# A change to a kernel

A Trainium2 kernel in raw Bass. Each change is traced through the code before it is run; then its result is given, and at the end why.

## The inputs

From the reference program:

~~~python
D_MODEL = 1024
BATCH = 1
SEQ = 256
DEPTH = 2
CHUNK = 64
N_MIXERS = 3
ALPHA = (2.0 * DEPTH) ** 0.25
BETA = (8.0 * DEPTH) ** -0.25
LN_EPS = 1e-5
RMS_EPS = 1e-6
SC_WIDTH = 3
MLA_HEADS = 8
QK_NOPE = 128
QK_ROPE = 64
V_HEAD = 128
Q_LORA = 3 * D_MODEL // 8
KV_LORA = D_MODEL // 4
ROPE_THETA = 10000.0
Q_BLOCK = 128
CONF_WIDTH = 31
D_FF = 4 * D_MODEL
N_A = len(range(0, DEPTH, N_MIXERS))
N_B = len(range(1, DEPTH, N_MIXERS))
N_C = len(range(2, DEPTH, N_MIXERS))
N_A_LAYERS = DEPTH // 2
N_B_LAYERS = DEPTH - N_A_LAYERS
EPS = 1e-6
D_RNN = D_MODEL
RG_HEADS = 4
RG_BLOCK = D_RNN // RG_HEADS
CONV_W = 4
RG_C = 8.0
HEAD_DIM = 128
N_HEADS = D_MODEL // HEAD_DIM
D_ATT = N_HEADS * HEAD_DIM
MOBA_BLOCK = 256
MOBA_TOPK = 3
Q_CHUNK = 16
NEG_INF = -1e30
_drawn_inputs = setup_inputs
def setup_inputs(seed=0):
    out = dict(first_inputs(seed))
    for name, value in second_inputs(seed + 1).items():
        if name != "x":
            out[name + "_2"] = value
    return out
def setup_inputs(seed=0):
    import zlib
    import numpy as np
    out = dict(_drawn_inputs(seed))
    spreads = {}
    factors = {'mla_g_q': 8.0,
     'mla_g_kv': 8.0,
     'mla_w_uk': 2.856,
     'norm_g_2': 8.0,
     'rg_conv_b_2': 7.553,
     'rg_b_a_2': 8.0,
     'rg_b_x_2': 8.0,
     'kv_norm_g_2': 8.0,
     'kv_mod_b_2': 8.0,
     'final_norm_g_2': 2.82}
    for name, (base, spread) in spreads.items():
        noise = np.random.default_rng([zlib.crc32(name.encode()), seed]).standard_normal(out[name].shape)
        drawn = base * np.exp(spread * noise) if base else spread * noise
        out[name] = jnp.asarray(drawn.astype(out[name].dtype))
    for name, factor in factors.items():
        out[name] = (out[name] * factor).astype(out[name].dtype)
    return out
~~~

## The kernel

This version passes the check below. Parts that the changes do not touch are left out, as marked.

~~~python
from contextlib import ExitStack
import concourse.bass as bass
import numpy as np
from concourse import mybir
F32 = mybir.dt.float32
F32R = mybir.dt.float32r
ALU = mybir.AluOpType
ACT = mybir.ActivationFunctionType
AXX = mybir.AxisListType.X
P = 128
SEQ, D, D_FF = 256, 1024, 4096
TB = SEQ // P
KT = D // P
# ... lines 14 to 16 left out
QT, CT = Q_LORA // P, KV_LORA // P
RG_C = 8.0
ALPHA = 4.0 ** 0.25
LN_EPS, RMS_EPS = 1e-5, 1e-6
NEG_INF = -1e30
GT = 2
FFG = D_FF // (GT * P)
MXG = D // (GT * P)
SCMODS = 2
NMOD = 2 * FFG
PIECE = 2048
RAW = 3
RING = 6
# ... lines 30 to 33 left out
FILL = 3
GROUPS = {"sc": MXG, "ff0": FFG, "mla": MXG, "ff1": FFG, "rg": MXG, "mo": MXG}
# ... lines 36 to 38 left out
    def add(phase, kind, n, cols=PIECE):
# ... lines 40 to 88 left out
    return phase in ("ff0", "ff1") and (kind == "up" and g >= 2 or kind == "down" and g == FFG - 1)
# ... lines 90 to 100 left out
def unit_table():
# ... lines 102 to 118 left out
    t.extend([("mla", "k", 0), ("mla", "k", 1), ("mla", "tq", 1), ("mla", "kpe"), ("mla", "k", 2), ("mla", "k", 3)])
    attention("mla", ("qn", "qp"))
    t.extend(("ff1", g) for g in range(FFG))
    t.extend([("gate", 0, 0), ("rg", "u", 0), ("rg", "u", 1), ("gate", 0, 1)])
    t.extend(("rg", kind, g) for g in range(MXG) for kind in "axg")
# ... lines 124 to 132 stand in the diff
def down_table():
    t = []
    for phase, groups in GROUPS.items():
        t.extend((phase, g, b) for g in range(groups - TAIL[phase]) for b in range(TB))
        t.extend((phase, g, b) for b in range(TB) for g in range(groups - TAIL[phase], groups))
    return t
DN = {key: n for n, key in enumerate(down_table())}
def last_unit(phase, kind, n):
    if kind == "up":
        return (phase, n)
    if phase == "mla" and kind == "q":
        return ("mla", "qp", n)
# ... lines 145 to 151 stand in the diff
    "relu": {"ff0": FFG, "ff1": FFG},
    "hidden_high": HIDDEN,
    "hidden_low": {p: n - FILL * (p in ("ff0", "ff1")) for p, n in HIDDEN.items()},
    "token_hidden": {"ff0": FILL, "ff1": FILL},
    "turned": {"ff0": FILL, "ff1": FILL},
# ... lines 157 to 163 stand in the diff
    "staged_0": {p: TB for p in SCALED},
    "staged_1": {p: TB for p in SCALED},
    "queries_staged": {"rs2": TB},
    "queries_high": {"rs2": 2 * TB + 1},
    "queries_low": {"rs2": 2 * TB + 1},
# ... lines 169 to 173 left out
def nth(signal, phase, i=0):
    count = 0
    if signal == "rstd_ready":
        phase, i = {"ln3": ("ln3", 2 * i), "rs1": ("ln3", 2 * i + 1)}.get(phase, (phase, i))
    for p, n in SIGNALS[signal].items():
        if p == phase:
            return count + i + 1
        count += n
    raise KeyError((signal, phase))
# ... lines 183 to 192 left out
def build(nc, weights, x_in, cols_in, consts_in, rows_in, out):
    with ExitStack() as ctx:
        def sb(name, shape, dt=F32):
            return ctx.enter_context(nc.sbuf_tensor(name, shape, dt))
        raw = sb("raw", [P, RAW, PIECE])
        w_high = sb("w_high", [P, RING, PIECE], F32R)
        w_low = sb("w_low", [P, RING, PIECE], F32R)
        x = sb("x", [P, TB, D])
        z = sb("z", [P, TB, D])
        xT_h = sb("xT_h", [P, KT, SEQ], F32R)
        xT_l = sb("xT_l", [P, KT, SEQ], F32R)
        stage = sb("stage", [P, 2, 512])
        rows = sb("rows", [P, 2, D])
        consts = sb("consts", [P, 2 * P + 2 * SEQ])
        ones = sb("ones", [P, P])
        cols = sb("cols", [P, NCOL])
        modcol = sb("modcol", [P, 2 * NMOD])
        buf_a = sb("buf_a", [P, 2, 512])
        buf_b = sb("buf_b", [P, 2, 512])
        hT_h = sb("hT_h", [P, HRING * GT, SEQ], F32R)
# ... lines 213 to 219 stand in the diff
        kT_f, area_f = flat(kT), flat(area)
        c_row, c_half = kT_f[:, 1024:], area_f[:, 1024:]
        stats = small[:, 0:48].rearrange("p (b n) -> p b n", b=2 * TB)
        mv = small[:, 48:56].rearrange("p (b n) -> p b n", b=2 * TB)
        ve = small[:, 56:60]
        rstd = small[:, 60:64]
# ... lines 226 to 231 stand in the diff
        def col(name, n=0):
            return cols[:, COL[name] + n:COL[name] + n + 1]
        def colrange(name, n=KT, start=0):
            return cols[:, COL[name] + start:COL[name] + start + n]
        def mcol(name, n):
# ... lines 237 to 239 left out
        Y = [[ctx.enter_context(nc.psum_tensor(f"Y{b}{h}", [P, 512], F32)) for h in range(2)] for b in range(TB)]
        bank = [ctx.enter_context(nc.psum_tensor(f"bank{n}", [P, 512], F32)) for n in range(PBANKS)]
        modulation = {"rs1": (lambda kt: A0[:, kt:kt + 1], lambda kt: mcol("shift0", kt)),
                      "rs2kv": (lambda kt: AK[:, kt:kt + 1], lambda kt: mcol("kv_shift", kt)),
                      "rs2": (lambda kt: A1[:, kt:kt + 1], lambda kt: mcol("shift1", kt))}
        def tok(b):
            return slice(b * P, (b + 1) * P)
        def sem(name):
            return ctx.enter_context(nc.semaphore(name))
        raw_in = [sem(f"raw_in{n}") for n in range(RAW)]
        half_high, half_low = sem("half_high"), sem("half_low")
        w_high_ready = sem("w_high_ready")
        raw_done = sem("raw_done")
        product = sem("product")
        transposed = sem("transposed")
        summed = sem("summed")
        evacuated = [sem(f"evacuated{n}") for n in range(PBANKS)]
        latent = sem("latent")
        c_in, c_tanh, mod_ready = sem("c_in"), sem("c_tanh"), sem("mod_ready")
        S = {name: sem(name) for name in SIGNALS}
        relu, hidden_high, hidden_low = S["relu"], S["hidden_high"], S["hidden_low"]
        x_in_done = [sem(f"x_in_done{b}") for b in range(TB)]
        part_in = [sem(f"part_in{n}") for n in range(3)]
        ident_in_done, consts_in_done, cols_in_done = sem("ident_in_done"), sem("consts_in_done"), sem("cols_in_done")
        gain_in, shift_in, key_turn_in = sem("gain_in"), sem("shift_in"), sem("key_turn_in")
        ones_ready, lam_exp_in, lam_exp = sem("ones_ready"), sem("lam_exp_in"), sem("lam_exp")
        prm_ready, diag_ready = sem("prm_ready"), sem("diag_ready")
        kpe_ready, lora_ready, lora_high, lora_low, rope_ready = sem("kpe_ready"), sem("lora_ready"), sem("lora_high"), sem("lora_low"), sem("rope_ready")
        u_ready, conv_ready, uc_high, uc_low = sem("u_ready"), sem("conv_ready"), sem("uc_high"), sem("uc_low")
        gate_tanh, decay_ready, ratio_ready, root_ready = sem("gate_tanh"), sem("decay_ready"), sem("ratio_ready"), sem("root_ready")
# ... lines 270 to 278 stand in the diff
            return Y[g // 2][g % 2]
        def await_evacuated(eng, *key):
            eng.wait_ge(evacuated[UN[key] % PBANKS], UN[key] // PBANKS + 1)
        def evacuates(*key):
# ... lines 283 to 285 left out
        def await_piece_used(eng, n):
            phase, kind, i = PIECES[n][0]
            if kind == "down":
                eng.wait_ge(summed, DN[phase, i, TB - 1] + 1)
# ... lines 290 to 315 left out
        def _(sp):
            def load_row(slot, which, semaphore):
                sp.dma_start(rows[:, slot, :], rows_in[which, :].partition_broadcast(P)).then_inc(semaphore, 16)
            for b in range(TB):
                sp.dma_start(x[:, b, :], x_in[b * P:(b + 1) * P, :]).then_inc(x_in_done[b], 16)
                if b == 0:
                    sp.dma_start(ident, consts_in[:, 0:P]).then_inc(ident_in_done, 16)
            half = PIECE // 2
            first, second = (weights[n * P * PIECE:(n + 1) * P * PIECE].rearrange("(p n) -> p n", p=P) for n in range(2))
            sp.dma_start(raw[:, 0, 0:512], first[:, 0:512]).then_inc(part_in[0], 16)
            sp.dma_start(raw[:, 0, 512:half], first[:, 512:half]).then_inc(part_in[1], 16)
            sp.dma_start(raw[:, 0, half:], first[:, half:]).then_inc(raw_in[0], 16)
            sp.dma_start(raw[:, 1, 0:half], second[:, 0:half]).then_inc(part_in[2], 16)
            sp.dma_start(raw[:, 1, half:], second[:, half:]).then_inc(raw_in[1], 16)
            start = 0
            for s, (kind, n) in enumerate(STREAM):
                if s >= RAW:
                    sp.wait_ge(raw_done, s - RAW + 1)
                src = weights[start:start + P * WIDTH[s]].rearrange("(p n) -> p n", p=P)
                if s >= 2:
                    sp.dma_start(raw[:, s % RAW, 0:WIDTH[s]], src).then_inc(raw_in[s % RAW], 16)
                start += P * WIDTH[s]
                if s == 2:
                    sp.dma_start(cols[:, :], cols_in).then_inc(cols_in_done, 16)
                    sp.dma_start(c_row, rows_in[9, :].partition_broadcast(P)).then_inc(c_in, 16)
                if s == RAW:
                    sp.dma_start(consts[:, P:], consts_in[:, P:2 * P + 2 * SEQ]).then_inc(consts_in_done, 16)
                key = PIECES[n][0] if kind == "w" else None
                which = {("sc", "down", 0): 0, ("ff0", "up", 8): 1, ("ff1", "up", 0): 2, ("ff1", "up", 8): 3}.get(key)
                if key == ("mla", "uk", 0):
                    await_evacuated(sp, "ff0", FFG - 1)
                    sp.dma_start(buf_a[:, 1, 2 * P:], consts_in[:, 2 * P + 2 * SEQ:]).then_inc(key_turn_in, 16)
                if which is not None:
                    if which in (1, 3):
                        sp.wait_ge(S["x_ready"], nth("x_ready", f"ln{which - 1}", 2 * TB - 1))
                    if which == 2:
                        await_product(sp, "mla", "S", HEADS - 1)
                        sp.dma_start(c_row, rows_in[9, :].partition_broadcast(P)).then_inc(c_in, 16)
                    load_row(0, 2 * which, gain_in)
# ... lines 355 to 365 stand in the diff
            mm = nc.tensor.matmul
            issued = [0, 0]
            def open_unit(*key):
                u = UN[key]
# ... lines 370 to 372 left out
            def in_order(*key):
                assert UN[key] == issued[0], (key, UNITS[issued[0]])
                issued[0] += 1
            def await_piece(n):
                pe.wait_ge(raw_done, AT["w", n] + 1)
            def await_xT(phase, b, q):
                pe.wait_ge(S["xT_low"], nth("xT_low", phase, 2 * b + q))
            def up_tile(dst, n, tile, kts, xh, xl, fresh=None):
                for kt in range(kts):
# ... lines 382 to 387 left out
                    high, low = w_high[:, n % RING, c:c + P], w_low[:, n % RING, c:c + P]
# ... lines 389 to 403 left out
            def up_block(dst, n, b, fresh, part=range(KT)):
                await_piece(n)
                o = dst[:, b * SEQ:(b + 1) * SEQ]
                high, low = (w[:, n % RING, :].rearrange("p (t k c) -> p t k c", t=GT, k=KT) for w in (w_high, w_low))
# ... lines 408 to 414 left out
            def turn(phase, g):
                pe.wait_ge(S["token_hidden"], nth("token_hidden", phase, g))
# ... lines 417 to 421 left out
            def token_major(dst, n, kts, width, c0, stride, b, xh, xl, first, final, fresh=None):
                for kt in range(kts):
                    if fresh and kt % 4 == 0:
                        await_xT(fresh, b, kt // 4)
                    c = kt * stride + c0
                    high, low = w_high[:, n % RING, c:c + width], w_low[:, n % RING, c:c + width]
                    mm(dst, xh[:, kt, tok(b)], high, start=first and kt == 0, stop=False)
                    mm(dst, xh[:, kt, tok(b)], low, start=False, stop=False)
                    last = mm(dst, xl[:, kt, tok(b)], high, start=False, stop=final and kt == kts - 1)
                return last
            def across(n, key, kts, width, c0=0, stride=None, xh=xT_h, xl=xT_l, blocks=range(TB)):
                dst = open_unit(*key)
                await_piece(n)
                for i, b in enumerate(blocks):
                    last = token_major(dst[:, i * width:(i + 1) * width], n, kts, width, c0, stride or width, b, xh, xl, True, True)
                in_order(*key)
                last.then_inc(product, 1)
            def down(phase, g, b, th=hT_h, tl=hT_l):
# ... lines 440 to 445 stand in the diff
                        await_evacuated(pe, phase, g)
                    else:
                        pe.wait_ge(hidden_low, nth("hidden_low", phase, g - FILL * (phase in ("ff0", "ff1"))))
                else:
                    for h in (GT * g, GT * g + 1) if phase == "mla" else ():
                        await_evacuated(pe, phase, "O", h)
                    if phase == "mo":
                        pe.wait_ge(S["o_low"], nth("o_low", phase, GT * g + GT - 1))
                    th, tl, t0 = head_tiles(phase, GT * g)
# ... lines 455 to 467 stand in the diff
                    for g in range(GROUPS[phase] - TAIL[phase], GROUPS[phase]):
                        if early and b and g == GROUPS[phase] - 1:
                            early()
                        down(phase, g, b, th, tl)
            def transposes(name, src, signal=None, blocks=range(TB), z_name=None):
                for b in blocks:
                    for q in range(2):
                        if signal:
                            pe.wait_ge(S[signal], nth(signal, name, 2 * b + q))
                        if z_name:
                            pe.wait_ge(S["z_ready"], nth("z_ready", z_name, 2 * b + q))
                        for i in range(4):
                            kt = 4 * q + i
                            last = nc.tensor.transpose(Y[b][q][:, i * P:(i + 1) * P], src[:, b, kt * P:(kt + 1) * P], ident)
                        last.then_inc(transposed, 1)
            def feed_forward(phase, fresh, early=None):
                first = [open_unit(phase, g) for g in range(FILL)]
# ... lines 485 to 488 left out
                for g in range(FILL):
                    in_order(phase, g)
                    up_block(first[g], PI[phase, "up", g], 1, fresh).then_inc(product, 1)
# ... lines 492 to 500 left out
            def gate_row(layer, n):
# ... lines 502 to 505 left out
                mm(dst[:, :], ones[:, :], diag[:, n * 512:(n + 1) * 512], start=True, stop=True).then_inc(product, 1)
# ... lines 507 to 522 left out
            def values(phase, heads, between=lambda: None):
                v = z if phase == "mla" else area_v
                for h in heads:
                    dst = open_unit(phase, "PT", h)
                    pe.wait_ge(S["probs"], nth("probs", phase, TB * h + 1))
# ... lines 528 to 534 left out
                for h in heads:
# ... lines 536 to 540 left out
                    mm(dst[:, P:SEQ], v[:, 1, h * P:(h + 1) * P], pT[:, SEQ:SEQ + P], start=False, stop=True).then_inc(product, 1)
# ... lines 542 to 658 left out
            up_block(inputs[0], PI["rg", "u", 0], 1, "rs1").then_inc(product, 1)
# ... lines 660 to 662 left out
            up_block(inputs[1], PI["rg", "u", 1], 1, "rs1", quarter[1]).then_inc(product, 1)
# ... lines 664 to 702 left out
            def project_moba(g):
                for kind in "qg":
                    n, dst = PI["mo", kind, g], open_unit("mo", kind, g)
                    await_piece(n)
                    for tile in range(GT):
                        for kt in range(KT):
# ... lines 709 to 712 left out
                            high, low = w_high[:, n % RING, c:c + P], w_low[:, n % RING, c:c + P]
                            mm(o, high, xh[:, kt, :], start=kt == 0, stop=False)
                            mm(o, high, xl[:, kt, :], start=False, stop=False)
                            last = mm(o, low, xh[:, kt, :], start=False, stop=kt == KT - 1)
                    in_order("mo", kind, g)
                    last.then_inc(product, 1)
            def await_q_moba(g):
                await_evacuated(pe, "mo", "q", g)
                if g == 0:
                    for b, n in ((0, 1), (1, 0), (1, 1)):
                        await_evacuated(pe, "mo", "v", b, n)
# ... lines 724 to 742 stand in the diff
            chain = [0]
            def link(instruction):
                chain[0] += 1
                instruction.then_inc(pool_chain, 1)
                pool.wait_ge(pool_chain, chain[0])
            nc.gpsimd.memset(ones[:, :], 1.0).then_inc(ones_ready, 1)
            link(nc.gpsimd.memset(minus_half, -0.5))
            def roots(*names, blocks=range(TB)):
                for b, name in [(b, name) for b in blocks for name in names]:
                    if name in SQUARES:
                        pool.wait_ge(S["squares"], nth("squares", name, 2 * b + 1))
                        link(nc.gpsimd.tensor_scalar(ve[:, b:b + 1], ssum[:, 2 * b:2 * b + 1], ssum[:, 2 * b + 1:2 * b + 2],
                                                     RMS_EPS * D, ALU.add, ALU.add))
                        nc.gpsimd.tensor_tensor(rstd[:, b:b + 1], ve[:, b:b + 1], minus_half[:, 0:1], ALU.pow)\
                            .then_inc(S["rstd_ready"], 1)
                    else:
                        pool.wait_ge(S["var_ready"], nth("var_ready", name, b))
                        root(slice(b, b + 1), mv[:, b, 1:2], LN_EPS)
            def root(n, src, epsilon):
                link(nc.gpsimd.tensor_scalar(ve[:, n], src, 1.0, epsilon, ALU.mult, ALU.add))
                nc.gpsimd.tensor_tensor(rstd[:, n], ve[:, n], minus_half[:, 0:n.stop - n.start], ALU.pow)\
                    .then_inc(S["rstd_ready"], 1)
# ... lines 765 to 771 left out
            roots("ln0")
            roots("ln1")
            for b in range(TB):
                for i in range(2):
                    n = TB * i + b
                    pool.wait_ge(S["var_ready"], nth("var_ready", "latent", 2 * b + i))
                    root(slice(n, n + 1), msq[:, n:n + 1], RMS_EPS)
            roots("ln2")
            roots("ln3", "rs1", blocks=[0])
            pool.wait_ge(mod_ready, 1)
            diagonals(0, 0)
            roots("ln3", blocks=[1])
            diagonals(0, 1)
            roots("rs1", blocks=[1])
            roots("rs2")
# ... lines 787 to 796 stand in the diff
            def split_ahead(key, ahead=AHEAD):
                while done[0] < len(PIECES) and done[0] <= PI[key] + ahead:
                    n = done[0]
                    s = AT["w", n]
                    if n == 1:
                        part_high(2, 1, 0, PIECE // 2)
                    act.wait_ge(raw_in[s % RAW], 16 * (s // RAW + 1))
                    if n >= RING:
                        await_piece_used(act, n - RING)
                    start = PIECE // 2 if n <= 1 else 0
                    nc.scalar.copy(w_high[:, n % RING, start:COLS[n]], raw[:, s % RAW, start:COLS[n]]).then_inc(w_high_ready, 1)
                    done[0] += 1
            def hidden_high_of(phase, g):
# ... lines 810 to 812 left out
                elif g >= back:
                    act.wait_ge(summed, DN[phase, g - back, TB - 1] + 1)
                t0 = hslot(phase, g)
                src = buf_b[:, g % 2, :].rearrange("p (t s) -> p t s", t=GT)
                nc.scalar.copy(hT_h[:, t0:t0 + GT, :], src).then_inc(hidden_high, 1)
            def turned_high(phase, g):
                act.wait_ge(S["turned"], nth("turned", phase, g))
                src = bank_of(phase, g)[:, :].rearrange("p (t s) -> p t s", t=GT)
                nc.scalar.copy(hT_h[:, hslot(phase, g):hslot(phase, g) + GT, :], src).then_inc(hidden_high, 1)
            def norm_transposed(name, blocks=range(TB)):
                for b in blocks:
                    for q in range(2):
                        await_transposed(act, name, b, q)
                        src = Y[b][q][:, :].rearrange("p (t s) -> p t s", t=4)
                        nc.scalar.copy(xT_h[:, 4 * q:4 * q + 4, tok(b)], src).then_inc(S["xT_high"], 1)
            def rms_squares(name, source, b):
                for h in range(2):
                    cut = slice(h * 512, (h + 1) * 512)
                    act.wait_ge(S["x_ready"], nth("x_ready", source, 2 * b + h))
                    squared = rows[:, 0, cut] if (name, b) == ("rs3", 0) else z[:, b, cut]
                    nc.scalar.activation(squared, x[:, b, cut], ACT.Square, accum_out=ssum[:, 2 * b + h:2 * b + h + 1])\
                        .then_inc(S["squares"], 1)
            def rms_scale(name, b):
                act.wait_ge(S["rstd_ready"], nth("rstd_ready", name, b))
                for h in range(2):
                    cut = slice(h * 512, (h + 1) * 512)
                    nc.scalar.mul(z[:, b, cut], x[:, b, cut], rstd[:, b:b + 1]).then_inc(S["z_ready"], 1)
            def scaled_transposed(name, b, gain, shift, between=lambda: None):
# ... lines 841 to 848 left out
                for q in range(2):
                    act.wait_ge(S[f"staged_{q}"], nth(f"staged_{q}", name, b))
# ... lines 851 to 854 left out
            def scaled_alone(name, b, gain, shift):
                for q in range(2):
# ... lines 857 to 861 left out
                    act.wait_ge(S[f"staged_{q}"], nth(f"staged_{q}", name, b))
                    nc.scalar.copy(xT_h[:, 4 * q:4 * q + 4, tok(b)], stage[:, q, :].rearrange("p (t s) -> p t s", t=4))\
                        .then_inc(S["xT_high"], 1)
            def queries_high(b):
                gain, shift = modulation["rs2"]
                act.wait_ge(S["xT_low"], nth("xT_low", "rs2kv", 2 * TB - 1))
# ... lines 868 to 872 left out
                nc.scalar.copy(hT_h[:, 0:4, tok(b)], stage[:, b, :].rearrange("p (t s) -> p t s", t=4)).then_inc(S["queries_high"], 1)
                act.wait_ge(S["queries_staged"], b + 1)
                nc.scalar.copy(hT_h[:, 4:6, tok(b)], buf_a[:, b, 0:2 * P].rearrange("p (t s) -> p t s", t=2)).then_inc(S["queries_high"], 1)
            def feed_forward(phase):
                for g in range(FFG):
# ... lines 878 to 880 left out
                    if g >= 2:
                        if g - 2 < FILL:
                            act.wait_ge(S["token_hidden"], nth("token_hidden", phase, g - 2))
# ... lines 884 to 909 left out
            def outputs_high(phase, heads):
                for h in heads:
# ... lines 912 to 915 left out
                    th, _, t = head_tiles(phase, h)
# ... lines 917 to 951 left out
            def latent_high(kind, b):
                await_evacuated(act, "mla", kind, b)
                t0, kts, src = (QT, CT, buf_b[:, 1, b * CT * P:(b + 1) * CT * P]) if kind == "tkv" else (0, QT, stage[:, b, 0:QT * P])
# ... lines 955 to 1034 left out
            for i in range(MXG):
# ... lines 1036 to 1046 left out
                nc.scalar.activation(area_f[:, 1536:2048], stage[:, 0, :], ACT.Square).then_inc(square_ready, 1)
# ... lines 1048 to 1057 left out
                nc.scalar.activation(thg, bank_of("rg", "g", i)[:, :], ACT.Tanh, scale=0.5).then_inc(gate_tanh, 1)
# ... lines 1059 to 1088 left out
            for g in range(MXG + 1):
# ... lines 1090 to 1093 left out
                if g < MXG:
                    split_ahead(("mo", "q", g))
                    await_product(act, "mo", "q", g)
                    if g == 0:
                        act.wait_ge(S["x_ready"], nth("x_ready", "rg", 2 * TB - 1))
                    t0 = GT * (g % 2)
                    nc.scalar.mul(q_all[:, t0:t0 + GT, :], bank_of("mo", "q", g)[:, :].rearrange("p (t s) -> p t s", t=2),
# ... lines 1101 to 1105 left out
                    nc.scalar.activation(stage[:, :, SEQ:], bank_of("mo", "g", g)[:, :].rearrange("p (t s) -> p t s", t=2),
                                         ACT.Tanh, scale=0.5).then_inc(gate_tanh, 1)
                else:
                    for n in range(2):
                        await_product(act, "gate", 1, n)
                        nc.scalar.copy(z[:, 1, n * 512:(n + 1) * 512], bank_of("gate", 1, n)[:, :]).then_inc(evacuates("gate", 1, n), 1)
                if g:
                    transposed_high("mo", heads)
                    outputs_high("mo", heads)
# ... lines 1115 to 1122 stand in the diff
            chain = [0]
            done = [0]
            tt, ts, stt = nc.vector.tensor_tensor, nc.vector.tensor_scalar, nc.vector.scalar_tensor_tensor
            def link(instruction):
                chain[0] += 1
                instruction.then_inc(dve_chain, 1)
                dve.wait_ge(dve_chain, chain[0])
            def f32(ap):
                return ap.bitcast(F32)
            def part_low(part, n, a, b):
                dve.wait_ge(half_high, part + 1)
                tt(w_low[:, n, a:b], raw[:, n, a:b], f32(w_high[:, n, a:b]), ALU.subtract).then_inc(half_low, 1)
            def split_ahead(key, ahead=AHEAD, mods=0):
                stop = AT["w", min(PI[key] + ahead, len(PIECES) - 1)] + mods
                assert all(kind == "mod" for kind, _ in STREAM[stop - mods + 1:stop + 1])
                while done[0] <= stop:
# ... lines 1139 to 1148 left out
                    else:
                        dve.wait_ge(raw_in[s % RAW], 16 * (s // RAW + 1))
                        for t in range(2):
                            part = slot[:, t * D:(t + 1) * D]
                            last = stt(out=part, in0=part, scalar=0.5, in1=c_row, op0=ALU.mult, op1=ALU.mult,
                                       accum_out=modcol[:, 2 * n + t:2 * n + t + 1])
                        last.then_inc(raw_done, 1)
                    done[0] += 1
            def hidden_low_of(phase, g):
                dve.wait_ge(hidden_high, nth("hidden_high", phase, g))
                t0 = hslot(phase, g)
                src = buf_b[:, g % 2, :].rearrange("p (t s) -> p t s", t=GT)
                tt(hT_l[:, t0:t0 + GT, :], src, f32(hT_h[:, t0:t0 + GT, :]), ALU.subtract).then_inc(hidden_low, 1)
            def marked(instruction):
                chain[0] += 1
                instruction.then_inc(dve_chain, 1)
                return chain[0]
            def await_rstd(name, b):
                dve.wait_ge(S["rstd_ready"], nth("rstd_ready", name, b))
            def turned_low(phase, g):
                dve.wait_ge(hidden_high, nth("hidden_high", phase, g))
                t0 = hslot(phase, g)
                src = bank_of(phase, g)[:, :].rearrange("p (t s) -> p t s", t=GT)
                tt(hT_l[:, t0:t0 + GT, :], src, f32(hT_h[:, t0:t0 + GT, :]), ALU.subtract).then_inc(evacuates(phase, g), 1)
            def layer_norm_sums(name, phase, b):
                dve.wait_ge(summed, DN[phase, GROUPS[phase] - 1, b] + 1)
                residual = [marked(stt(out=Y[b][h][:, :], in0=x[:, b, h * 512:(h + 1) * 512], scalar=ALPHA,
                                       in1=Y[b][h][:, :], op0=ALU.mult, op1=ALU.add)) for h in range(2)]
                for h in range(2):
                    dve.wait_ge(dve_chain, residual[h])
# ... lines 1179 to 1181 left out
                dve.wait_ge(S["var_ready"], nth("var_ready", name, b))
            def layer_norm_apply(name, b, between=lambda: None):
                n = int(name[2])
                dve.wait_ge(gain_in, 16 * (n + 1))
                centred = [marked(stt(out=Y[b][h][:, :], in0=Y[b][h][:, :], scalar=mv[:, b, 0:1],
                                      in1=rows[:, 0, h * 512:(h + 1) * 512], op0=ALU.subtract, op1=ALU.mult)) for h in range(2)]
                dve.wait_ge(shift_in, 16 * (n + 1))
                between()
                await_rstd(name, b)
                for h in range(2):
                    dve.wait_ge(dve_chain, centred[h])
                    stt(out=x[:, b, h * 512:(h + 1) * 512], in0=Y[b][h][:, :], scalar=rstd[:, b:b + 1],
                        in1=rows[:, 1, h * 512:(h + 1) * 512], op0=ALU.mult, op1=ALU.add).then_inc(S["x_ready"], 1)
            def gated_residual(phase, layer, b):
# ... lines 1196 to 1215 stand in the diff
                   f32(xT_h[:, 4 * q:4 * q + 4, tok(b)]), ALU.subtract).then_inc(S["xT_low"], 1)
            def split_transposed(name, b, gain, shift):
                await_transposed(dve, name, b, 1)
                for i in range(4):
                    last = ts(stage[:, 1, i * P:(i + 1) * P], Y[b][1][:, i * P:(i + 1) * P], gain(4 + i), shift(4 + i),
# ... lines 1221 to 1224 left out
                dve.wait_ge(S["xT_low"], nth("xT_low", name, 2 * b + 1))
            def low_transposed(name, b):
                for q in range(2):
                    dve.wait_ge(S["xT_high"], nth("xT_high", name, 2 * b + q))
                    tt(xT_l[:, 4 * q:4 * q + 4, tok(b)], Y[b][q][:, :].rearrange("p (t s) -> p t s", t=4),
                       f32(xT_h[:, 4 * q:4 * q + 4, tok(b)]), ALU.subtract).then_inc(S["xT_low"], 1)
            def modulation_parameters():
                tt(modcol[:, :], modcol[:, :], colrange("mod_b", 2 * NMOD), ALU.add).then_inc(mod_ready, 1)
# ... lines 1233 to 1236 left out
                ts(prm[:, 0:3, :], prm[:, 0:3, :], float(D) ** 0.5, None, ALU.mult).then_inc(prm_ready, 1)
# ... lines 1238 to 1252 left out
            def feed_forward(phase):
                for g in range(FFG):
                    if g == 0 or g >= FILL:
                        split_ahead((phase, "up", g), AHEAD if g else AHEAD - 1)
                    dve.wait_ge(relu, nth("relu", phase, g))
                    if 2 <= g < FILL + 2:
                        dve.wait_ge(S["turned"], nth("turned", phase, g - 2))
# ... lines 1260 to 1270 left out
            def softmax(phase, heads):
# ... lines 1272 to 1281 left out
                for h in heads:
# ... lines 1283 to 1285 left out
                    for b in range(TB):
                        p = buf_a[:, h % 2, b * SEQ:b * SEQ + (b + 1) * P]
                        ts(p, p, rinv[:, c + b:c + b + 1], None, ALU.mult).then_inc(S["probs"], 1)
            def outputs_low(phase, heads):
# ... lines 1290 to 1293 left out
                for h in heads:
                    th, tl, t = head_tiles(phase, h)
                    dve.wait_ge(S["o_high"], nth("o_high", phase, h))
# ... lines 1297 to 1299 left out
                    else:
                        tt(tl[:, t, :], stage[:, h % 2, 0:SEQ], f32(th[:, t, :]), ALU.subtract).then_inc(S["o_low"], 1)
# ... lines 1302 to 1372 left out
            def latent_gained(i, b):
                kts, gain, unit = (QT, "g_q", ("mla", "tq", b)) if i else (CT, "g_kv", ("mla", "tkv", b))
# ... lines 1375 to 1379 left out
            def latent_low(i, b):
                dve.wait_ge(lora_high, 2 * b + i + 1)
                t0, kts, src = (0, QT, stage[:, b, 0:QT * P]) if i else (QT, CT, buf_b[:, 1, b * CT * P:(b + 1) * CT * P])
# ... lines 1383 to 1467 left out
            def convolved_low(g):
                dve.wait_ge(uc_high, g + 1)
                tt(hT_l[:, 4:6, :], kT[:, 2 * (g % 2):2 * (g % 2) + 2, :], f32(hT_h[:, 4:6, :]), ALU.subtract).then_inc(uc_low, 1)
# ... lines 1471 to 1475 left out
            for i in range(MXG):
# ... lines 1477 to 1485 left out
                stt(out=ratio, in0=area_f[:, 1536:2048], scalar=1.0, in1=th_l, op0=ALU.add, op1=ALU.mult).then_inc(ratio_ready, 1)
# ... lines 1487 to 1489 left out
                stt(out=th_x, in0=th_x, scalar=1.0, in1=uc, op0=ALU.add, op1=ALU.mult).then_inc(gated_ready, 1)
# ... lines 1491 to 1503 left out
                stt(out=buf_b[:, i % 2, :], in0=hs, scalar=0.5, in1=sg, op0=ALU.mult, op1=ALU.mult).then_inc(rg_hidden, 1)
# ... lines 1505 to 1534 left out
            tt(xT_l[:, 6:8, :].rearrange("p t (b s) -> p t b s", b=TB), buf_a[:, :, 2 * P:].rearrange("p b (t s) -> p t b s", t=2),
               f32(xT_h[:, 6:8, :]).rearrange("p t (b s) -> p t b s", b=TB), ALU.subtract).then_inc(S["queries_low"], 1)
            for g in range(MXG + 1):
# ... lines 1538 to 1540 left out
                if g < MXG:
                    split_ahead(("mo", "q", g))
                    split_ahead(("mo", "g", g))
                    dve.wait_ge(gate_tanh, MXG + g + 1)
                    t0 = 2 * GT + GT * (g % 2)
                    stt(out=q_all[:, t0:t0 + GT, :], in0=stage[:, :, SEQ:], scalar=1.0,
                        in1=bank_of("mo", "g", g)[:, :].rearrange("p (t s) -> p t s", t=2),
                        op0=ALU.add, op1=ALU.mult).then_inc(evacuates("mo", "g", g), 1)
# ... lines 1549 to 1563 stand in the diff
    return w.reshape(kts, P, n // width, width).transpose(1, 2, 0, 3).reshape(P, -1)
def k_major(w, kts):
    return w.reshape(kts, P, w.shape[1]).transpose(1, 0, 2).reshape(P, -1)
def piece_of(i, phase, kind, g):
    sl = slice(g * GT * P, (g + 1) * GT * P)
# ... lines 1569 to 1572 left out
    if phase == "sc":
        return tiles(i["sc_w_in"][0][:, "BCh".index(kind) * D:][:, sl], KT)
# ... lines 1575 to 1627 left out
def kernel(**inputs):
# ... lines 1629 to 1631 left out
    rows = np.stack([i["ln_mix_g"][0], i["ln_mix_b"][0], i["ln_ff_g"][0], i["ln_ff_b"][0],
# ... lines 1633 to 1641 left out
~~~

## The check

Each version is built for the chip and then run in the instruction-level simulator with its race detector on. The run must end, and the outputs must be finite and agree with the reference within bounds. A version can fail by a data race, a semaphore race, a deadlock, NaN or inf, wrong values, a read of memory that it has not written, or a refusal by the build. The simulator fills memory that was never written with NaN and refuses most reads of bytes that still belong to an earlier tile.

## Change 1, to the kernel above

~~~diff
--- before.py
+++ after.py
@@ -124,9 +124,11 @@
     t.extend(("mo", "v", b, n) for b in range(TB) for n in range(2))
     t.extend(("mo", "k", g) for g in range(MXG))
     attention("mo", "qg")
+    t.append(("last",))
     return t
 UNITS = unit_table()
 UN = {key: n for n, key in enumerate(UNITS)}
+LAST = [(0, 512), (512, 768), (768, 1024)]
 NORMS = ("init", "ln0", "ln1", "ln2", "rs1", "rs2kv")
 TR = {key: n for n, key in enumerate((name, b, q) for name in NORMS for b in range(TB) for q in range(2))}
 SCALED = ("rs1", "rs2kv")
@@ -145,7 +147,7 @@
     return {"uk": ("mla", "k", 3), "uv": ("mla", "v", 1, 1),
             "ax": ("rg", "x", n), "v": ("mo", "v", TB - 1, n // 2)}.get(kind, (phase, kind, n))
 LAYER_NORMS = {"ln0": TB, "ln1": TB, "latent": 2 * TB, "ln2": TB, "ln3": TB}
-SQUARES = {"rs1": 2 * TB, "rs2": 2 * TB, "rs3": 2 * TB}
+SQUARES = {"rs1": 2 * TB, "rs2": 2 * TB, "rs3": TB + len(LAST)}
 ROOTS = {"ln0": TB, "ln1": TB, "latent": 2 * TB, "ln2": TB, "ln3": 2 * TB, "rs2": TB, "rs3": TB}
 HIDDEN = {"sc": MXG, "ff0": FFG, "ff1": FFG, "rg": MXG}
 SIGNALS = {
@@ -157,7 +159,7 @@
     "var_ready": LAYER_NORMS,
     "squares": SQUARES,
     "rstd_ready": ROOTS,
-    "x_ready": {"ln0": 2 * TB, "ln1": 2 * TB, "ln2": 2 * TB, "ln3": 2 * TB, "rg": 2 * TB, "mo": 2 * TB},
+    "x_ready": {"ln0": 2 * TB, "ln1": 2 * TB, "ln2": 2 * TB, "ln3": 2 * TB, "rg": 2 * TB, "mo": TB + len(LAST)},
     "z_ready": {"rs1": 2 * TB, "rs2": 2 * TB},
     "xT_high": {p: 2 * TB for p in NORMS},
     "xT_low": {p: 2 * TB for p in NORMS},
@@ -213,7 +215,7 @@
         hT_l = sb("hT_l", [P, HRING * GT, SEQ], F32R)
         kT = sb("kT", [P, KT, SEQ])
         area = sb("area", [P, KT, SEQ])
-        small = sb("small", [P, 87])
+        small = sb("small", [P, 121])
         ident, tri = consts[:, 0:P], consts[:, P:2 * P]
         cosT, sinT = consts[:, 2 * P:2 * P + SEQ], consts[:, 2 * P + SEQ:]
         flat = lambda t: t[:, :, :].rearrange("p a b -> p (a b)")
@@ -226,6 +228,7 @@
         minus_half = small[:, 77:79]
         msq = small[:, 79:83]
         ssum = small[:, 83:87]
+        last_sums, touch = small[:, 87:89], small[:, 89:121].rearrange("p (n k) -> p n k", n=2)
         nmx, rsum, rinv = (small[:, 65 + 4 * n:69 + 4 * n] for n in range(3))
         prm = sb("prm", [P, 12, KT])
         A0, A1, AK, HBA, HBX, C4 = (prm[:, n, :] for n in range(6))
@@ -270,9 +273,13 @@
         square_ready, rg_hidden = sem("square_ready"), sem("rg_hidden")
         gated_ready, scan_ready = sem("gated_ready"), sem("scan_ready")
         dve_chain, pool_chain = sem("dve_chain"), sem("pool_chain")
+        touched, gained = sem("touched"), sem("gained")
+        last_scaled = [sem(f"last_scaled{h}") for h in range(2)]
         last_half, final_gain, out_ready, out_done = sem("last_half"), sem("final_gain"), sem("out_ready"), sem("out_done")
         def bank_of(*key):
             return bank[UN[key] % PBANKS]
+        def last_bank(c0, c1, unit):
+            return unit("last")[:, 0:c1 - c0] if c1 == D else Y[1][c0 // 512][:, 0:c1 - c0]
         def await_product(eng, *key):
             eng.wait_ge(product, UN[key] + 1)
         def u_bank(g):
@@ -355,11 +362,15 @@
                     load_row(1, 2 * which + 1, shift_in)
             await_evacuated(sp, "mo", "O", HEADS - 1)
             load_row(1, 8, shift_in)
-            for b in range(TB):
-                for h in range(2):
-                    cut = slice(h * 512, (h + 1) * 512)
-                    sp.wait_ge(out_ready, 2 * b + h + 1)
-                    sp.dma_start(out[b * P:(b + 1) * P, cut], x[:, b, cut]).then_inc(out_done, 16)
+            for h in range(2):
+                cut = slice(h * 512, (h + 1) * 512)
+                sp.wait_ge(out_ready, h + 1)
+                sp.dma_start(out[0:P, cut], x[:, 0, cut]).then_inc(out_done, 16)
+            for h in range(2):
+                cut = slice(h * 512, (h + 1) * 512)
+                sp.wait_ge(last_scaled[h], 1)
+                sp.dma_start(out[P:2 * P, cut], x[:, 1, cut]).then_inc(out_done, 16)
+            sp.wait_ge(touched, 16 * 2)
             sp.wait_ge(out_done, 16 * 2 * TB)
         @block.tensor
         def _(pe):
@@ -440,6 +451,7 @@
                 assert DN[phase, g, b] == issued[1]
                 issued[1] += 1
                 n = PI[phase, "down", g]
+                cuts = LAST[0:2] if (phase, b) == ("mo", 1) else [(0, 512), (512, 1024)]
                 if th is hT_h:
                     t0 = hslot(phase, g)
                     if phase in ("ff0", "ff1") and g < FILL:
@@ -455,13 +467,13 @@
                 await_piece(n)
                 for t in range(GT):
                     first, final = g == 0 and t == 0, g == GROUPS[phase] - 1 and t == GT - 1
-                    high = [w_high[:, n % RING, t * D + h * 512:t * D + (h + 1) * 512] for h in range(2)]
-                    low = [w_low[:, n % RING, t * D + h * 512:t * D + (h + 1) * 512] for h in range(2)]
+                    high, low = ([w[:, n % RING, t * D + c0:t * D + c1] for c0, c1 in cuts] for w in (w_high, w_low))
+                    dst = [Y[b][h][:, 0:c1 - c0] for h, (c0, c1) in enumerate(cuts)]
                     for h in range(2):
-                        mm(Y[b][h][:, :], th[:, t0 + t, tok(b)], high[h], start=first, stop=False)
-                        mm(Y[b][h][:, :], th[:, t0 + t, tok(b)], low[h], start=False, stop=False)
+                        mm(dst[h], th[:, t0 + t, tok(b)], high[h], start=first, stop=False)
+                        mm(dst[h], th[:, t0 + t, tok(b)], low[h], start=False, stop=False)
                     for h in range(2):
-                        last = mm(Y[b][h][:, :], tl[:, t0 + t, tok(b)], high[h], start=False, stop=final)
+                        last = mm(dst[h], tl[:, t0 + t, tok(b)], high[h], start=False, stop=final)
                 last.then_inc(summed, 1)
             def tail(phase, th=hT_h, tl=hT_l, early=None):
                 for b in range(TB):
@@ -724,19 +736,20 @@
             attention("mo", project_moba, await_q_moba, lambda: [gate_row(1, n) for n in range(2)])
             for g in range(1, MXG):
                 down("mo", g, 0, xT_h, xT_l)
-            for h in range(2):
-                for g in range(1, MXG):
+            for c0, c1 in LAST:
+                dst = last_bank(c0, c1, open_unit)
+                for g in range(c0 // 768 ^ 1, MXG):
                     n = PI["mo", "down", g]
                     th, tl, t0 = head_tiles("mo", GT * g)
                     for t in range(GT):
-                        c = t * D + h * 512
-                        high, low = w_high[:, n % RING, c:c + 512], w_low[:, n % RING, c:c + 512]
-                        final = g == MXG - 1 and t == GT - 1
-                        mm(Y[1][h][:, :], th[:, t0 + t, tok(1)], high, start=False, stop=False)
-                        mm(Y[1][h][:, :], th[:, t0 + t, tok(1)], low, start=False, stop=False)
-                        last = mm(Y[1][h][:, :], tl[:, t0 + t, tok(1)], high, start=False, stop=final)
+                        high, low = (w[:, n % RING, t * D + c0:t * D + c1] for w in (w_high, w_low))
+                        first, final = g == t == 0, g == MXG - 1 and t == GT - 1
+                        mm(dst, th[:, t0 + t, tok(1)], high, start=first, stop=False)
+                        mm(dst, th[:, t0 + t, tok(1)], low, start=False, stop=False)
+                        last = mm(dst, tl[:, t0 + t, tok(1)], high, start=False, stop=final)
                 last.then_inc(last_half, 1)
             issued[1] += MXG - 1
+            in_order("last")
             assert issued == [len(UNITS), len(DN)]
         @block.gpsimd
         def _(pool):
@@ -787,10 +800,17 @@
             await_transposed(pool, "rs2kv", TB - 1, 1)
             for n in range(2):
                 diagonals(1, n)
-            roots("rs3")
+            roots("rs3", blocks=[0])
+            pool.wait_ge(S["squares"], nth("squares", "rs3", 3))
+            link(nc.gpsimd.tensor_scalar(last_sums[:, 0:1], ssum[:, 2:3], ssum[:, 3:4], RMS_EPS * D, ALU.add, ALU.add))
+            pool.wait_ge(S["squares"], nth("squares", "rs3", 4))
+            link(nc.gpsimd.tensor_scalar(ve[:, 1:2], last_sums[:, 1:2], last_sums[:, 0:1], 0.0, ALU.add, ALU.add))
+            nc.gpsimd.tensor_tensor(rstd[:, 1:2], ve[:, 1:2], minus_half[:, 0:1], ALU.pow).then_inc(S["rstd_ready"], 1)
         @block.scalar
         def _(act):
             done = [0]
+            act.dma_start(touch[:, 0, :], weights[0:P * PIECE].rearrange("(p n) -> p n", p=P)[:, 0:16]).then_inc(touched, 16)
+            act.dma_start(touch[:, 1, :], x_in[P:2 * P, 0:16]).then_inc(touched, 16)
             def part_high(part, n, a, b):
                 act.wait_ge(part_in[part], 16)
                 nc.scalar.copy(w_high[:, n, a:b], raw[:, n, a:b]).then_inc(half_high, 1)
@@ -1115,8 +1135,16 @@
             split_ahead(("mo", "down", 0))
             act.wait_ge(shift_in, 16 * 5)
             nc.scalar.mul(rows[:, 1, :], rows[:, 1, :], float(D) ** 0.5).then_inc(final_gain, 1)
-            for b in range(TB):
-                rms_squares("rs3", "mo", b)
+            rms_squares("rs3", "mo", 0)
+            for i, (c0, c1) in enumerate(LAST):
+                act.wait_ge(S["x_ready"], nth("x_ready", "mo", TB + i))
+                nc.scalar.activation(rows[:, 0, c0:c1], x[:, 1, c0:c1], ACT.Square,
+                                     accum_out=ssum[:, 2 + i:3 + i] if i < 2 else last_sums[:, 1:2]).then_inc(S["squares"], 1)
+            act.wait_ge(S["rstd_ready"], nth("rstd_ready", "rs3", 1))
+            for c0, c1 in LAST[1:]:
+                act.wait_ge(gained, 2 if c0 == 512 else 3)
+                last = nc.scalar.mul(x[:, 1, c0:c1], z[:, 0, c0:c1], rstd[:, 1:2])
+            last.then_inc(last_scaled[1], 1)
             assert done[0] == len(PIECES)
         @block.vector
         def _(dve):
@@ -1196,20 +1224,15 @@
                 if b == 0:
                     for n in range(2):
                         await_evacuated(dve, "gate", layer, n)
-                by_column = (phase, b) == ("mo", 1)
-                if not by_column:
-                    dve.wait_ge(summed, DN[phase, GROUPS[phase] - 1, b] + 1)
+                dve.wait_ge(summed, DN[phase, GROUPS[phase] - 1, b] + 1)
                 gate = rows[:, 0, :] if layer == 0 else z[:, 1, :]
                 gated = []
                 for h in range(2):
-                    if by_column:
-                        dve.wait_ge(last_half, h + 1)
                     gated.append(marked(tt(Y[b][h][:, :], Y[b][h][:, :], gate[:, h * 512:(h + 1) * 512], ALU.mult)))
-                    if by_column or h:
-                        for i in [h] if by_column else range(2):
-                            cut = slice(i * 512, (i + 1) * 512)
-                            dve.wait_ge(dve_chain, gated[i])
-                            tt(x[:, b, cut], x[:, b, cut], Y[b][i][:, :], ALU.add).then_inc(S["x_ready"], 1)
+                for h in range(2):
+                    cut = slice(h * 512, (h + 1) * 512)
+                    dve.wait_ge(dve_chain, gated[h])
+                    tt(x[:, b, cut], x[:, b, cut], Y[b][h][:, :], ALU.add).then_inc(S["x_ready"], 1)
             def staged_low(name, b, q):
                 dve.wait_ge(S["xT_high"], nth("xT_high", name, 2 * b + q))
                 tt(xT_l[:, 4 * q:4 * q + 4, tok(b)], stage[:, q, :].rearrange("p (t s) -> p t s", t=4),
@@ -1549,15 +1572,32 @@
                 if g:
                     outputs_low("mo", heads)
             split_ahead(("mo", "down", 0))
-            for b in range(TB):
-                gated_residual("mo", 1, b)
-                if b == 0:
-                    dve.wait_ge(final_gain, 1)
-                await_rstd("rs3", b)
-                for h in range(2):
-                    cut = slice(h * 512, (h + 1) * 512)
-                    stt(out=x[:, b, cut], in0=x[:, b, cut], scalar=rstd[:, b:b + 1], in1=rows[:, 1, cut], op0=ALU.mult, op1=ALU.mult)\
-                        .then_inc(out_ready, 1)
+            gated_residual("mo", 1, 0)
+            dve.wait_ge(final_gain, 1)
+            await_rstd("rs3", 0)
+            for h in range(2):
+                cut = slice(h * 512, (h + 1) * 512)
+                stt(out=x[:, 0, cut], in0=x[:, 0, cut], scalar=rstd[:, 0:1], in1=rows[:, 1, cut], op0=ALU.mult, op1=ALU.mult)\
+                    .then_inc(out_ready, 1)
+            def gate_taken(i):
+                c0, c1 = LAST[i]
+                dst = last_bank(c0, c1, bank_of)
+                dve.wait_ge(last_half, i + 1)
+                link(tt(dst, dst, z[:, 1, c0:c1], ALU.mult))
+                tt(x[:, 1, c0:c1], x[:, 1, c0:c1], dst, ALU.add).then_inc(S["x_ready"], 1)
+            def gain_taken(i):
+                c0, c1 = LAST[i]
+                dve.wait_ge(S["x_ready"], nth("x_ready", "mo", TB + i))
+                tt(z[:, 0, c0:c1], x[:, 1, c0:c1], rows[:, 1, c0:c1], ALU.mult).then_inc(gained, 1)
+            gate_taken(0)
+            gain_taken(0)
+            for i in (1, 2):
+                gate_taken(i)
+            for i in (1, 2):
+                gain_taken(i)
+            await_rstd("rs3", 1)
+            dve.wait_ge(gained, 1)
+            ts(x[:, 1, 0:512], z[:, 0, 0:512], rstd[:, 1:2], None, ALU.mult).then_inc(last_scaled[0], 1)
             assert done[0] == len(STREAM)
 def tiles(w, kts, width=P):
     k, n = w.shape
~~~

### Trace

1. Hunks in order.
- Unit `("last",)` appended, taking PSUM `bank[UN % PBANKS]`; `LAST` holds three column cuts.
- `squares["rs3"]` and `x_ready["mo"]` go from 4 to 5.
- `small` grows from 87 to 121 columns: `last_sums` 87:89, `touch` 89:121.
- New semaphores `touched`, `gained`, `last_scaled[0..1]`; helper `last_bank`.
- SP: block 1 stores wait on `last_scaled[h]`; a final wait on `touched`.
- PE `down`: narrower cuts for ("mo", 1); the tail runs three cuts.
- Pool: the `rs3` block 1 root comes from three partial sums.
- ACT: two `touch` DMAs; three squares into `rows[:, 0]`; two muls into `x[:, 1, 512:]`.
- DVE: the `by_column` path is removed; `gate_taken`, `gain_taken` and a last `ts` are added.

2. PE tail loop. `MXG` = 1024/256 = 4. In `c0 // 768 ^ 1` the division binds first.
- c0=0: 0^1=1, g=1..3, `Y[1][0][:, 0:512]`.
- c0=512: 0^1=1, g=1..3, `Y[1][1][:, 0:256]`.
- c0=768: 1^1=0, g=0..3, the `last` bank columns 0:256.

`first` is `g == t == 0`, true only in the third cut, which opens a new group. The first two cuts continue the groups that `down("mo", 0, 1)` opened with `start=first` on `Y[1][0][:, 0:512]` and `Y[1][1][:, 0:256]`. Weight columns `t * D + c0:t * D + c1` match in both places. The three groups sit in three separate PSUM tensors, so no `start` clears another group's bits. `last_half` counts 1, 2, 3.

3. Is the piece ("mo","down",0) still in the ring when the third cut rereads it? A slot n is overwritten by piece n+6 after `await_piece_used`, which waits only for `summed` of `down("mo",0,1)`. If a piece lay six or more after it, the slot would be overwritten early. ACT's last call is `split_ahead(("mo", "down", 0))` followed by `assert done[0] == len(PIECES)`, so the last piece is at most `AHEAD` after it; the three other mo downs are needed last. The piece table and `AHEAD` are left out, so the exact distance is not shown. With the four down pieces closing the table, the distance is 3, under `RING` = 6. The g=0 head tiles (`head_tiles("mo", 0)`) are also reread; that function is left out. `down("mo", g, 0)` waited for `o_low` of all heads and for each piece.

4. The `last` bank. `open_unit("last")` is left out in body; `await_evacuated` and `evacuates` show one evacuation count per unit on each bank. Being the final unit, it needs no evacuation of its own. `in_order("last")` follows all other units, and `issued[0]` reaches `len(UNITS)`. DVE touches it only after `dve.wait_ge(last_half, 3)`. Bank conflicts: `gate_taken(0)` works on `Y[1][0]` while PE writes `Y[1][1]`; `gate_taken(1)` works on `Y[1][1]` while PE writes the `last` bank. They differ each time, which is what the Trainium skill's "PSUM — Partial Sum Buffer" demands of two engines at once.

5. Counts. `x_ready` for "mo": two from `gated_residual("mo", 1, 0)`, three from `gate_taken`, total 5 = `TB + len(LAST)`. The waits `nth("x_ready","mo", TB + i)` mean the 3rd, 4th and 5th. All increments come from DVE. `squares` for "rs3": two from `rms_squares("rs3","mo",0)`, three new, total 5. Pool's index 3 is the second new square (`ssum[:, 2:4]` written); index 4 is the third (`last_sums[:, 1:2]`). `rstd_ready` "rs3" stays 2: one from `roots(blocks=[0])`, one from the new `pow`.

6. Pool arithmetic. `last_sums[0]` = ssum2 + ssum3 + `RMS_EPS * D`; `ve[1]` = last_sums1 + last_sums0 + 0. The first `link` orders `last_sums[0]` before its use as pointer scalar, the second orders `ve` before `pow`. All operands are SBUF, legal for GpSimd. Overwriting `rstd[:, 1:2]` and `ssum[:, 2:4]` happens behind the `x_ready` "mo" block 1 counts, which lie behind the whole mo attention and so behind the `rs2` readers.

7. ACT squares write `rows[:, 0, c0:c1]`, already written by the block 0 squares on ACT. Is that write-after-write ordered? DVE executes `await_rstd("rs3", 0)` before `gate_taken(0)`; that count comes from Pool after `squares` index 1. So block 0 squares complete, then `x_ready` 3 fires, then ACT writes again. The three new squares use disjoint columns and disjoint accumulator outputs.

8. `gain_taken` writes `z[:, 0, c0:c1]`, new here. Last readers of `z[:, 0]` shown: the mla values and the transposes on PE, with `rms_scale` on ACT as writer. `gain_taken(i)` waits for `x_ready`, which follows `last_half`, the final PE work; the Trainium skill's "TensorE: Matmul & The Clock Gate" states that matmuls end in program order. Other uses of `z` within mo attention are left out. The same wait covers the DVE read-after-write on `x[:, 1, c0:c1]`. `rows[:, 1]` is covered by `dve.wait_ge(final_gain, 1)`; the gate `z[:, 1]` by the `await_evacuated(dve, "gate", 1, n)` at b == 0. In `gate_taken`, `link` separates the write of `dst` from its read; each `tt` has one PSUM tensor as input.

9. Final writes to `x[:, 1]`. DVE's `ts` writes columns 0:512, earlier read by ACT square 0 and by `gain_taken(0)`. `await_rstd("rs3", 1)` follows all squares via Pool; `dve.wait_ge(gained, 1)` covers the gain's read and its `z` write. ACT's muls write 512:768 after `gained` 2 and 768:1024 after `gained` 3; DVE increments in the order 0, 1, 2. `rstd_ready` orders them behind ACT's own squares of those columns. The value is x·gain·√D·rstd, as for block 0.

10. Only the second mul increments `last_scaled[1]`, and SP then reads 512:1024. Does it cover the first mul? Both run on ScalarE's datapath, whose queue the PSUM page of the skill calls strict FIFO; the increment is attached to the later engine instruction. The kernel's `last.then_inc(raw_done, 1)` has the same form. The later completion on an in-order pipeline covers the earlier write.

11. Removed waits: `last_half` waits reappear in `gate_taken`; block 1's `out_ready` waits are replaced. `out_ready` now reaches 2, all SP asks. `out_done` gets four DMAs, 64 = `16 * 2 * TB`, only the full count waited.

12. `touch` DMAs. Plain fp32 copies [128, 16] from ACT, contiguous 64-byte rows, into disjoint halves that nothing reads. Two share `touched`, and only the total 32 is waited. Space grows by 136 bytes per partition; `HRING` and `NCOL` are left out, so no total can be formed. Four more semaphores are small against the 256 on the core, of which some are reserved.

13. Deadlock? DVE: block 0 root, `last_half` 1..3, own `x_ready`, then `rstd_ready`. ACT squares need only `x_ready`; Pool needs only `squares`; ACT muls need `gained`, raised before DVE waits for the root. PE's tail waits on nothing from this chain. No cycle forms.

14. Weighing: counts, banks and values agree, and each shown new access has an ordering line. The riskiest is the third cut's reread of the g=0 weights, bounded by the `len(PIECES)` assert after the last `split_ahead`, and of the g=0 head tiles; next is the `z[:, 0]` write, closed by `dve.wait_ge(S["x_ready"], nth("x_ready", "mo", TB + i))`. The forecast is a pass.

Verdict before the run: it passes the check (chance of passing: 77 in 100).

### Result

The version passed the check.

## Why change 1 passed

A near version failed with a data race:

~~~text
PsumBankConflict: PSUM bank conflict (core 0): DVE READ(Y11) and the earlier PE WRITE(Y11) both use PSUM bank 3, partitions 0-31, and nothing orders them: the earlier instruction is PE instruction #5123 and engine DVE is only synchronized with PE instructions through #5105.
Prior Instruction I-6134 :  PE Matmult out=[dt.float32@Y11_set+256:[[512, 128], [1, 256]]] in=[dt.float32r@w_high_set+5888:[[12288, 128], [1, 256]], dt.float32r@hT_l_set+384:[[1536, 128], [1, 128]]] start_tensor_calc=False stop_tensor_calc=True tile_size=(128, 128) tile_position=(0, 0)  update:S[last_half]++1
[cut]
~~~

From that version to this one:

~~~diff
--- before.py
+++ after.py
@@ -125,4 +125,5 @@
     t.extend(("mo", "k", g) for g in range(MXG))
     attention("mo", "qg")
+    t.append(("last",))
     return t
 UNITS = unit_table()
@@ -278,4 +279,6 @@
         def bank_of(*key):
             return bank[UN[key] % PBANKS]
+        def last_bank(c0, c1, unit):
+            return unit("last")[:, 0:c1 - c0] if c1 == D else Y[1][c0 // 512][:, 0:c1 - c0]
         def await_product(eng, *key):
             eng.wait_ge(product, UN[key] + 1)
@@ -449,4 +452,5 @@
                 issued[1] += 1
                 n = PI[phase, "down", g]
+                cuts = LAST[0:2] if (phase, b) == ("mo", 1) else [(0, 512), (512, 1024)]
                 if th is hT_h:
                     t0 = hslot(phase, g)
@@ -464,11 +468,11 @@
                 for t in range(GT):
                     first, final = g == 0 and t == 0, g == GROUPS[phase] - 1 and t == GT - 1
-                    high = [w_high[:, n % RING, t * D + h * 512:t * D + (h + 1) * 512] for h in range(2)]
-                    low = [w_low[:, n % RING, t * D + h * 512:t * D + (h + 1) * 512] for h in range(2)]
+                    high, low = ([w[:, n % RING, t * D + c0:t * D + c1] for c0, c1 in cuts] for w in (w_high, w_low))
+                    dst = [Y[b][h][:, 0:c1 - c0] for h, (c0, c1) in enumerate(cuts)]
                     for h in range(2):
-                        mm(Y[b][h][:, :], th[:, t0 + t, tok(b)], high[h], start=first, stop=False)
-                        mm(Y[b][h][:, :], th[:, t0 + t, tok(b)], low[h], start=False, stop=False)
+                        mm(dst[h], th[:, t0 + t, tok(b)], high[h], start=first, stop=False)
+                        mm(dst[h], th[:, t0 + t, tok(b)], low[h], start=False, stop=False)
                     for h in range(2):
-                        last = mm(Y[b][h][:, :], tl[:, t0 + t, tok(b)], high[h], start=False, stop=final)
+                        last = mm(dst[h], tl[:, t0 + t, tok(b)], high[h], start=False, stop=final)
                 last.then_inc(summed, 1)
             def tail(phase, th=hT_h, tl=hT_l, early=None):
@@ -734,16 +738,17 @@
                 down("mo", g, 0, xT_h, xT_l)
             for c0, c1 in LAST:
-                dst = Y[1][c0 // 512][:, c0 % 512:c0 % 512 + c1 - c0]
-                for g in range(1, MXG):
+                dst = last_bank(c0, c1, open_unit)
+                for g in range(c0 // 768 ^ 1, MXG):
                     n = PI["mo", "down", g]
                     th, tl, t0 = head_tiles("mo", GT * g)
                     for t in range(GT):
                         high, low = (w[:, n % RING, t * D + c0:t * D + c1] for w in (w_high, w_low))
-                        final = c1 % 512 == 0 and g == MXG - 1 and t == GT - 1
-                        mm(dst, th[:, t0 + t, tok(1)], high, start=False, stop=False)
+                        first, final = g == t == 0, g == MXG - 1 and t == GT - 1
+                        mm(dst, th[:, t0 + t, tok(1)], high, start=first, stop=False)
                         mm(dst, th[:, t0 + t, tok(1)], low, start=False, stop=False)
                         last = mm(dst, tl[:, t0 + t, tok(1)], high, start=False, stop=final)
                 last.then_inc(last_half, 1)
             issued[1] += MXG - 1
+            in_order("last")
             assert issued == [len(UNITS), len(DN)]
         @block.gpsimd
@@ -1577,5 +1582,5 @@
             def gate_taken(i):
                 c0, c1 = LAST[i]
-                dst = Y[1][c0 // 512][:, c0 % 512:c0 % 512 + c1 - c0]
+                dst = last_bank(c0, c1, bank_of)
                 dve.wait_ge(last_half, i + 1)
                 link(tt(dst, dst, z[:, 1, c0:c1], ALU.mult))
~~~

The riskiest place is the PE tail, where DVE's `gate_taken(i)` works on cut i while PE still accumulates later cuts. The rule comes from the Trainium skill's "PSUM — Partial Sum Buffer": two engines on one bank and quadrant collide even on disjoint columns. The message applies the same rule.

The near version put cuts 1 and 2 at `c0 % 512` in `Y[1][1]`, columns 0:256 and 256:512. The message names the PE write at `Y11_set+256`, 256 wide, updating `last_half`: cut 2's final matmul. DVE is synchronized through #5105, 18 instructions before #5123, and cut 2 there has 3 × 2 × 3 = 18 matmuls. So DVE had waited for `last_half` 2 only. The DVE instruction is cut from the message, which calls it only a read of `Y11`; behind that count both `tt` of `gate_taken(1)` read `Y[1][1]`.

`last_bank` keeps it right: `unit("last")[:, 0:c1 - c0] if c1 == D` gives cut 2 another PSUM tensor, which DVE touches after `dve.wait_ge(last_half, i + 1)` with i = 2. `cuts = LAST[0:2]` drops those columns from `down`, and `c0 // 768 ^ 1` with `start=first` recomputes them from g = 0. Before the change, each `last_half` count covered a whole `Y[1][h]`. A chip run: not run.

The trace in hindsight. Step 4 decided it, placing DVE and PE on different banks; step 14 ranked other accesses above this one. Step 8 is false at "`last_half`, the final PE work": `gain_taken(0)` follows count 1, with 18 + 24 = 42 matmuls still to come. They read no `z`, so the conclusion stands. Step 8 also names only `rms_scale` as writer of `z[:, 0]`; `rms_squares` writes `z[:, b, cut]` too, except for ("rs3", 0), but those writes lie before `rms_scale`, which waits for the root of those squares. Step 3 guessed the piece distance of 3 and lacked `head_tiles`; steps 4, 8 and 12 rested on left-out lines. The pass settles these for the simulator. Step 10 inferred ScalarE completion order from a FIFO queue and from passing code; the skill states completion order for matmuls, so on the chip this stays open.

To carry over. When a matmul output is cut into column pieces so another engine can start early, check for each piece's wait which bank PE writes next; disjoint columns of one bank still collide. Where no partial sum from the old bank is added in, a piece moved to its own bank needs its whole accumulation there, here opened with `start`.
